# A change to a kernel

A Trainium2 kernel in raw Bass. Each change is traced through the code before it is run; then its result is given, and at the end why.

## The inputs

From the reference program:

~~~python
D_MODEL = 1024
BATCH = 1
SEQ = 2048
DEPTH = 1
DEC_BATCH = 8
DEC_SEQ = 16
PAST_LEN = 1024
CHUNK = 64
HG_HEADS = 4
HG_DK = 128
HG_DV = 128
HG_WIDTH = HG_HEADS * HG_DV
RW_HEADS = 8
RW_HEAD = 64
RW_WIDTH = RW_HEADS * RW_HEAD
MIX_WIDTH = HG_WIDTH + RW_WIDTH
HG_PROJ = 2 * HG_HEADS * HG_DK + 2 * HG_WIDTH
RW_PROJ = 3 * RW_WIDTH
IN_WIDTH = HG_PROJ + RW_PROJ
RW_DECAY_LORA = 64
RW_ICLR_LORA = 64
RW_VRES_LORA = 32
RW_GATE_LORA = 128
N_GROUPS = 4
EXPERTS_PER_GROUP = 8
N_EXPERTS = N_GROUPS * EXPERTS_PER_GROUP
TOP_K = 2
D_EXPERT = 512
MOE_BLOCK = 128
NORM_EPS = 1e-6
RW_GN_EPS = 64e-5
kernel_name = 'hybrid_hgrn2_rwkv7_hmoe_stream_step'
~~~

The reference program's inputs, by name, type and shape:

~~~text
x_prompt: float32 [1, 2048, 1024]
x_sample: float32 [8, 16, 1024]
state_hgrn: float32 [1, 8, 4, 128, 128]
state_rwkv: float32 [1, 8, 8, 64, 64]
state_shift: float32 [1, 8, 1024]
c_prompt: float32 [1, 1024]
c_sample: float32 [8, 1024]
w_ada: float32 [1, 1024, 6144]
b_ada: float32 [1, 6144]
norm_mix_w: float32 [1, 1024]
norm_ffn_w: float32 [1, 1024]
w_in: float32 [1, 1024, 3584]
w_out: float32 [1, 1024, 1024]
hg_lb_logits: float32 [1, 512]
hg_norm_w: float32 [1, 512]
rw_mu_proj: float32 [1, 1536]
rw_mu_lora: float32 [1, 3, 1024]
rw_w0: float32 [1, 512]
rw_w1: float32 [1, 1024, 64]
rw_w2: float32 [1, 64, 512]
rw_a0: float32 [1, 512]
rw_a1: float32 [1, 1024, 64]
rw_a2: float32 [1, 64, 512]
rw_g1: float32 [1, 1024, 128]
rw_g2: float32 [1, 128, 512]
rw_mu_vres: float32 [0, 1024]
rw_v0: float32 [0, 512]
rw_v1: float32 [0, 1024, 32]
rw_v2: float32 [0, 32, 512]
rw_kk: float32 [1, 512]
rw_ka: float32 [1, 512]
rw_rk: float32 [1, 8, 64]
rw_ln_w: float32 [1, 512]
rw_ln_b: float32 [1, 512]
router_g_w: float32 [1, 1024, 4]
router_g_b: float32 [1, 4]
router_e_w: float32 [1, 4, 1024, 8]
router_e_b: float32 [1, 4, 8]
w_gate: float32 [1, 32, 1024, 512]
w_up: float32 [1, 32, 1024, 512]
w_down: float32 [1, 32, 512, 1024]
final_norm_w: float32 [1024]
~~~

## The kernel

This version passes the check below. Parts that the changes do not touch are left out, as marked.

~~~python
from contextlib import ExitStack
import numpy as np
import concourse.bass as bass
from concourse import mybir
from concourse.bass import ds
F32 = mybir.dt.float32
I32 = mybir.dt.int32
U32 = mybir.dt.uint32
ALU = mybir.AluOpType
ACT = mybir.ActivationFunctionType
AX = mybir.AxisListType
D = 1024
KD = D // 128
SEQ = 2048
NSEQ, DEC = 8, 16
T = SEQ + NSEQ * DEC
NT = T // 128
PT = SEQ // 128
# ... lines 19 to 25 left out
NORM_EPS = 1e-6
# ... lines 27 to 37 left out
SHIFT1, SCALE1, GATE1, SHIFT2, SCALE2, GATE2 = range(6)
C_ID, C_CUM, C_ONES, C_HEAD, C_PAIR, C_PAIR_DEC, C_LEVEL, C_LEVEL_T = 0, 1, 2, 3, 4, 5, 6, 9
# ... lines 40 to 52 left out
def at(i, per, const):
    return const if i is None else i * per + const
# ... lines 55 to 60 left out
def project(nc, t, bonus, ends):
    names = []
    with ExitStack() as ctx:
        def sb(name, shape, dt=F32):
            return ctx.enter_context(nc.sbuf_tensor("pj_" + name, shape, dt))
        sems = {}
        def ev(name):
            if name not in sems:
                sems[name] = sem_of(nc, names, "pj_" + name)
            return sems[name]
# ... lines 71 to 87 left out
        ident = sb("ident", [128, 128])
# ... lines 89 to 94 left out
        bias = sb("bias", [128, 3, 512])
# ... lines 96 to 100 left out
        stat = sb("stat", [128, 2, 4])
        one = sb("one", [128, 1])
        spare = rk[:, :, :].rearrange("p a b -> p (a b)").rearrange("p (a n) -> p a n", n=D)
# ... lines 104 to 111 left out
        AR0, AR1, BK0, BK1, V, R, U, CS, E2, A, SQ, BN = [rk[:, n, :] for n in range(12)]
# ... lines 113 to 142 left out
        block = ctx.enter_context(nc.Block())
        @block.gpsimd
        def _(eng):
            w_in = t["w_in"][0].rearrange("(k p) n -> p k n", p=128)
            eng.memset(one[:, :], 1.0)
            eng.memset(cT[:, :, :], 0.0).then_inc(ev("cT_cleared"), 1)
            eng.wait_ge(ev("ada_seen"), 1)
            eng.dma_start(wt[:, :, :], w_in[:, :, COL_I:COL_I + 512]).then_inc(ev("wt_in"), 16)
            for n, name in enumerate(("rw_w1", "rw_a1", "rw_g1")):
                c0, cn = 64 * n, 64 if n < 2 else 128
                eng.dma_start(lora_w[:, :, c0:c0 + cn], t[name][0].rearrange("(k p) n -> p k n", p=128)).then_inc(ev("lora_in"), 16)
            for n in range(2 * KD):
                k, r = n % KD, 1 + n // KD
                if n >= 2:
                    eng.wait_ge(ev("ada_used"), n - 1)
                eng.dma_start(ada[:, n % 2, :], t["w_ada"][0, 128 * k:128 * k + 128, 2048 * r:2048 * r + 2048]).then_inc(ev(f"ada_in{n % 2}"), 16)
            eng.wait_ge(ev("ada_used"), 2 * KD)
            eng.wait_ge(ev("i_done"), NT)
            eng.dma_start(wt[:, :, :], w_in[:, :, COL_G:COL_G + 512]).then_inc(ev("wt_in"), 16)
            for c in range(4):
                for j, c0 in enumerate((COL_R, COL_K, COL_V, COL_Q, COL_F)):
                    if c:
                        eng.wait_ge(ev(("r_made", "k_made", "v_made", "q_made", "f_made")[j]), NG * c)
                    eng.dma_start(wc[:, j, :, :], w_in[:, :, c0 + 128 * c:c0 + 128 * c + 128]).then_inc(ev(f"wc_in{j}"), 16)
        @block.sync
        def _(eng):
# ... lines 169 to 252 left out
        def _(eng):
# ... lines 254 to 401 left out
        def _(eng):
# ... lines 403 to 474 left out
            for n, c, g in pairs():
                w, k0 = width(g), token(g)
                def scaled(out, bank, mu, name):
# ... lines 478 to 501 left out
                eng.activation(SQ[:, 0:w], BK1[:, 0:w], ACT.Square, scale=column("kk", c)).then_inc(ev("sq_made"), 1)
# ... lines 503 to 513 left out
                eng.activation(z[:, 0:w], z[:, 0:w], ACT.Exp, scale=-1.0).then_inc(ev("z_exp"), 1)
                eng.wait_ge(ev("z_exp"), n + 1)
                eng.activation(z[:, 0:w], z[:, 0:w], ACT.Ln, bias=one[:, :]).then_inc(ev("z_made"), 1)
                eng.wait_ge(ev("norm_read"), n + 1)
                eng.activation(SQ[:, 0:w], SQ[:, 0:w], ACT.Ln).then_inc(ev("norm_log"), 1)
# ... lines 519 to 521 left out
                eng.activation(AR0[:, 0:w], U[:, 0:w], ACT.Exp, scale=-DECAY).then_inc(ev("e_made"), 1)
                eng.wait_ge(ev("norm_log"), n + 1)
                eng.activation(SQ[:, 0:w], SQ[:, 0:w], ACT.Exp, scale=-0.5).then_inc(ev("rs_made"), 1)
                for s0 in range(0, N_LEVELS, 2):
                    eng.wait_ge(ev("d_apart"), 3 * n + s0 // 2 + 1)
                    ws = level_widths(g)[s0]
                    eng.activation(hk[:, s0:s0 + 2, 0:ws], hk[:, s0:s0 + 2, 0:ws], ACT.Exp).then_inc(ev("d_exp"), 1)
                eng.wait_ge(ev("kd_apart"), n + 1)
                eng.activation(hk[:, HK_B:HK_KD + 1, 0:w], hk[:, HK_B:HK_KD + 1, 0:w], ACT.Exp).then_inc(ev("b_exp"), 1)
        @block.vector
        def _(eng):
# ... lines 533 to 549 left out
            def keep_mod(r):
# ... lines 551 to 560 left out
                eng.tensor_tensor(mod[:, :], P[4][:, :], bias[:, r, :], ALU.add).then_inc(ev("mod_read"), 1)
# ... lines 562 to 566 left out
                eng.sem_inc(ev("mod_done"), 1)
            def norm(m):
                eng.wait_ge(ev("squared"), m + 1)
                eng.tensor_scalar(stat[:, m % 2, 1:2], stat[:, m % 2, 0:1], 1.0 / D, NORM_EPS, ALU.mult, ALU.add).then_inc(ev("var_ready"), 1)
                eng.wait_ge(ev("root_ready"), m + 1)
                eng.tensor_scalar(xn[:, m % 2, :], x[:, m % 2, :], stat[:, m % 2, 3:4], None, ALU.mult).then_inc(ev("xn_ready"), 1)
            def keep_h(m):
# ... lines 574 to 579 left out
                for a in range(2):
                    dst = hT_cols(m)[:, 4 * a:4 * a + 4, :].rearrange("p k (s t) -> p k s t", s=NSEQ)
                    scale, shift = [mod_T[:, :, 32 * (2 * kind + a) + 1:32 * (2 * kind + a) + 9].unsqueeze(3).to_broadcast([128, 4, NSEQ, DEC]) for kind in (1, 0)]
# ... lines 583 to 631 left out
            def keep_bonus(n, c, g):
                eng.wait_ge(ev("bonus_made"), n + 1)
                for odd in range(2):
                    tiles = [ck // 2 for ck in chunks(g) if ck % 2 == odd]
# ... lines 636 to 640 left out
            for n, c, g in pairs():
# ... lines 642 to 645 left out
                def mix(j, out, bank, scaled, done):
                    mu = prm[:, 4 * j + c:4 * j + c + 1]
                    eng.wait_ge(ev(scaled), n + 1)
# ... lines 649 to 656 left out
                    eng.scalar_tensor_tensor(out[:, 1:wp], bank[:, 0:wp - 1], mu, out[:, 1:wp], ALU.mult, ALU.add).then_inc(ev(done), 1)
# ... lines 658 to 681 left out
                for lv, ws in enumerate(level_widths(g)):
                    half = 1 << lv
                    src = B[:, 0:ws].rearrange("p (n a l) -> p n a l", a=2, l=half)
                    dst = hk[:, lv, 0:ws].rearrange("p (n a l) -> p n a l", a=2, l=half)
# ... lines 686 to 688 left out
                    if lv % 2:
                        settle()
                        eng.sem_inc(ev("d_apart"), 1)
# ... lines 692 to 696 left out
                eng.sem_inc(ev("kd_apart"), 1)
# ... lines 698 to 718 left out
                eng.sem_inc(ev("rk_ready"), 1)
# ... lines 720 to 733 left out
                eng.sem_inc(ev("hk_ready"), 1)
            keep_bonus(PAIRS - 1, 3, NG - 1)
    finish(nc, names)
def recur(nc, t, bonus, ends):
    names = []
    with ExitStack() as ctx:
        def sb(name, shape, dt=F32):
            return ctx.enter_context(nc.sbuf_tensor("re_" + name, shape, dt))
        sems = {}
        def ev(name):
            if name not in sems:
                sems[name] = sem_of(nc, names, "re_" + name)
            return sems[name]
# ... lines 747 to 767 left out
        S = sb("S", [128, 2, 4, 128])
# ... lines 769 to 789 left out
        P_X, P_Y, P_XT, P_S, P_ST, P_O = [ctx.enter_context(nc.psum_tensor(f"re_P{b}", [128, 512], F32)) for b in range(6)]
# ... lines 791 to 814 left out
        ident = const[:, C_ID, :]
        def before(f, per):
            return f * per
        block = ctx.enter_context(nc.Block())
        @block.sync
        def _(eng):
# ... lines 821 to 843 left out
            for n, name in enumerate(("rw_ln_w", "rw_ln_b")):
                eng.dma_start(rows[:, n, :], t[name].to_broadcast([128, 512])).then_inc(ev("rows_in"), 16)
# ... lines 846 to 866 left out
            eng.wait_ge(ev("sd_kept"), NSEQ)
# ... lines 868 to 873 left out
            eng.wait_ge(ev("s_out"), 32 + 16 * (1 + NSEQ))
# ... lines 875 to 877 left out
        def _(eng):
# ... lines 879 to 946 left out
            def y_out(b):
# ... lines 948 to 974 left out
            def make_y(f, lv):
# ... lines 976 to 985 left out
                ins.then_inc(ev("y_made"), 1)
# ... lines 987 to 1106 left out
            eng.wait_ge(ev("state_in"), 16 * (1 + NSEQ))
# ... lines 1108 to 1115 left out
            eng.wait_ge(ev("st_kept"), 2 * PT)
# ... lines 1117 to 1186 left out
        def _(eng):
# ... lines 1188 to 1211 left out
            for i in range(TAIL + 1):
# ... lines 1213 to 1221 left out
                if back:
                    eng.wait_ge(ev("o_made"), b + 1)
                    eng.activation(osq[:, :], P_O[:, :], ACT.Square).then_inc(ev("o_squared"), 1)
# ... lines 1225 to 1230 left out
                if back:
                    eng.wait_ge(ev("o_var"), b + 1)
                    eng.activation(hst[:, 1, :], hst[:, 1, :], ACT.Ln).then_inc(ev("o_log"), 1)
                    eng.wait_ge(ev("o_log"), b + 1)
                    eng.activation(hst[:, 1, :], hst[:, 1, :], ACT.Exp, scale=-0.5).then_inc(ev("o_root"), 1)
                for lv in range(2, levels(f)):
                    keep_xt(f, lv - 1)
                    if back and lv == 2:
                        eng.wait_ge(ev("y_centred"), b + 1)
                        eng.activation(ysq[:, :], yc[:, :], ACT.Square).then_inc(ev("y_squared"), 1)
                    if lv < levels(f) - 1:
                        keep_x(f, lv)
                    if back and lv == 3:
                        eng.wait_ge(ev("y_var"), b + 1)
                        eng.activation(rst[:, 2, :], rst[:, 1, :], ACT.Ln).then_inc(ev("y_log"), 1)
                        eng.wait_ge(ev("y_log"), b + 1)
                        eng.activation(rst[:, 2, :], rst[:, 2, :], ACT.Exp, scale=-0.5).then_inc(ev("y_root"), 1)
# ... lines 1248 to 1256 left out
            eng.activation(osq[:, :], P_O[:, :], ACT.Square).then_inc(ev("o_squared"), 1)
            eng.wait_ge(ev("as_made"), 2 * TAIL + 1)
            eng.copy(by_parity(G[:, :]), all_g(slice(0, 128))).then_inc(ev("g_kept"), 1)
            eng.wait_ge(ev("sa_made"), 2 * TAIL + 1)
            eng.wait_ge(ev("yo_made"), TAIL)
            eng.copy(by_parity(SA[:, :]), all_g(slice(0, 128))).then_inc(ev("sa_kept"), 1)
# ... lines 1263 to 1266 left out
            eng.activation(hst[:, 1, :], hst[:, 1, :], ACT.Ln).then_inc(ev("o_log"), 1)
            eng.wait_ge(ev("o_log"), TAIL + 1)
            eng.activation(hst[:, 1, :], hst[:, 1, :], ACT.Exp, scale=-0.5).then_inc(ev("o_root"), 1)
            eng.wait_ge(ev("y_centred"), TAIL + 1)
            eng.activation(ysq[:, :], yc[:, :], ACT.Square).then_inc(ev("y_squared"), 1)
            eng.wait_ge(ev("y_var"), TAIL + 1)
            eng.activation(rst[:, 2, :], rst[:, 1, :], ACT.Ln).then_inc(ev("y_log"), 1)
            eng.wait_ge(ev("y_log"), TAIL + 1)
            eng.activation(rst[:, 2, :], rst[:, 2, :], ACT.Exp, scale=-0.5).then_inc(ev("y_root"), 1)
# ... lines 1276 to 1279 left out
        def _(eng):
# ... lines 1281 to 1293 left out
            eng.sem_inc(ev("zeroed"), 1)
# ... lines 1295 to 1313 left out
            def update_st(b, c):
# ... lines 1315 to 1318 left out
                eng.tensor_tensor(ST[:, :, :], sum_[:, :, :], ends[:, 0, :, 2 * b + c:2 * b + c + 1].to_broadcast([128, 4, RW_N]), ALU.mult).then_inc(ev("st_kept"), 1)
                eng.wait_ge(ev("st_kept"), 2 * b + c + 1)
            def mask_products(f, n):
                eng.wait_ge(ev("product_made"), 4 * f + n + 1)
                bank = (P_S, P_X, P_Y, P_XT)[n]
                out = (LB[f % 2], MK)[n // 2][:, :, :, :].rearrange("p (m e) a b -> p e m (a b)", e=2)[:, n % 2, :, :]
                mask = const[:, C_PAIR if f < TAIL else C_PAIR_DEC, :].unsqueeze(1).to_broadcast([128, 4, 128])
                eng.tensor_tensor(out, heads(bank[:, :], 4), mask, ALU.mult).then_inc(ev("product_kept"), 1)
# ... lines 1327 to 1329 left out
            def mask_y(f, lv):
                last = lv == levels(f) - 1
                eng.wait_ge(ev("y_made"), before(f, 5) + lv)
                for g in range(2):
                    src = heads(P_Y[:, 256 * g:256 * g + 256], 4)
                    if lv == 1 or last:
                        out = Y1 if lv == 1 else Y3 if lv == 3 else Y5
                        eng.copy_predicated(out[:, 4 * g:4 * g + 4, :], level_mask(C_LEVEL_T, lv).bitcast(U32).unsqueeze(1).to_broadcast([128, 4, CH]), src).then_inc(ev("y_kept"), 1)
                    else:
                        eng.tensor_tensor(Y[:, 4 * g:4 * g + 4, :], src, level_mask(C_LEVEL_T, lv).unsqueeze(1).to_broadcast([128, 4, CH]), ALU.mult).then_inc(ev("y_kept"), 1)
            def mask_score(f, r):
# ... lines 1341 to 1344 left out
                for n in range(2 * r, min(2 * r + 2, levels(f) + 1)):
                    src = heads(P_S[:, 256 * (n % 2):256 * (n % 2) + 256], 4)
                    if n == 0:
                        eng.tensor_tensor(out, src, eye[:, :].unsqueeze(1).to_broadcast([128, 4, CH]), ALU.mult).then_inc(ev("scored"), 1)
                    else:
                        eng.wait_ge(ev("scored"), before(f, 7) + n)
                        eng.copy_predicated(out, level_mask(C_LEVEL, n - 1).bitcast(U32).unsqueeze(1).to_broadcast([128, 4, CH]), src).then_inc(ev("scored"), 1)
            def keep_xtf(f):
                eng.wait_ge(ev("xtf_made"), f + 1)
                for g in range(2):
                    eng.tensor_tensor(XTF[f % 2][:, 4 * g:4 * g + 4, :], heads(P_XT[:, 256 * g:256 * g + 256], 4),
                                      eye[:, :].unsqueeze(1).to_broadcast([128, 4, CH]), ALU.subtract).then_inc(ev("xtf_kept"), 1)
            def o_variance(b):
# ... lines 1358 to 1360 left out
                eng.tensor_scalar(hst[:, 1, :], hst[:, 0, :], 1.0 / 128, NORM_EPS, ALU.mult, ALU.add).then_inc(ev("o_var"), 1)
            def o_scale(b):
# ... lines 1363 to 1366 left out
                eng.tensor_tensor(heads(mix[p][:, 0:512], 4), heads(P_O[:, :], 4), hst[:, 1, :].unsqueeze(2).to_broadcast([128, 4, 128]), ALU.mult).then_inc(ev("o_scaled"), 1)
                eng.wait_ge(ev("o_scaled"), b + 1)
                step(eng.tensor_tensor(mix[p][:, 0:512], mix[p][:, 0:512], tmb[p][:, 1, :], ALU.mult))
            def y_centre(b):
                y8 = P_EO[:, :, 256:512].rearrange("p e (m v) -> p e m v", m=4)
                mean = rst[:, 0, :].rearrange("p (m e) -> p e m", e=2)
# ... lines 1373 to 1377 left out
                eng.tensor_tensor(by_parity(yc[:, :]), y8, mean.unsqueeze(3).to_broadcast([128, 2, 4, RW_N]), ALU.subtract).then_inc(ev("y_centred"), 1)
# ... lines 1379 to 1448 left out
            eng.sem_inc(ev("back_masked"), 1)
# ... lines 1450 to 1477 left out
N_GROUPS, PER_GROUP = 4, 8
N_EXPERTS = N_GROUPS * PER_GROUP
TOP_K = 2
D_EXPERT = 512
BLOCK = 64
MAX_BLOCKS = T * TOP_K // BLOCK + N_EXPERTS
N_KEPT = 12
PACK = 64
LOWEST = -3.0e38
def load_expert(eng, t, e, gate_up, down, loaded, matrices=range(3)):
# ... lines 1488 to 1490 left out
def merge(nc, t, expert, gates, wgu, wd, loaded):
    names = []
    with ExitStack() as ctx:
        def sb(name, shape, dt=F32):
            return ctx.enter_context(nc.sbuf_tensor("merge_" + name, shape, dt))
        sems = {}
        def ev(name):
            if name not in sems:
                sems[name] = sem_of(nc, names, "merge_" + name)
            return sems[name]
# ... lines 1501 to 1505 left out
        maps = sb("maps", [128, 2, 3, D])
        ident = sb("ident", [128, 128])
# ... lines 1508 to 1511 left out
        x1 = sb("x1", [128, 2, D])
        h2 = sb("h2", [128, 2, D])
        h2T = sb("h2T", [128, KD, 128])
        stat = sb("stat", [128, 4])
# ... lines 1516 to 1521 left out
        pick = sb("pick", [128, N_GROUPS, PER_GROUP])
# ... lines 1523 to 1528 left out
        block = ctx.enter_context(nc.Block())
        LOOP = (NT - 5) // 2
        def tiles(eng, body):
            body(None, 0)
            body(None, 1)
            with eng.Fori(0, LOOP) as i:
                body(i, 2)
                body(i, 3)
            for n in range(2 * LOOP + 2, NT):
                body(None, n)
        @block.sync
        def _(eng):
            def at_tile(i, n):
                return n * 128 if i is None else i * 256 + n * 128
            def load_m(i, n):
                if n >= 2:
                    eng.wait_ge(ev("m_turned"), at(i, 2, n - 1))
                eng.dma_start(m_in[:, n % 2, :], t["mix"][ds(at_tile(i, n), 128), :]).then_inc(ev(f"m_in{n % 2}"), 16)
# ... lines 1547 to 1552 left out
            def body(i, n):
                p = n % 2
                ahead = not (i is None and n + 2 > NT - 1)
                if ahead:
                    load_m(i, n + 2)
                eng.wait_ge(ev("x1_ready"), at(i, 2, n + 1))
                eng.dma_start(t["x1"][ds(at_tile(i, n), 128), :], x1[:, p, :]).then_inc(ev(f"x1_out{p}"), 16)
                if ahead:
                    load_x(i, n + 2)
                eng.wait_ge(ev("h2_ready"), at(i, 2, n + 1))
                eng.dma_start(t["h2"][ds(at_tile(i, n), 128), :], h2[:, p, :]).then_inc(ev(f"h2_out{p}"), 16)
                if i is None:
                    for e, matrix in {0: [(0, 0)], 1: [(0, 1)], NT - 3: [(0, 2), (1, 0)], NT - 2: [(1, 1)], NT - 1: [(1, 2)]}.get(n, []):
                        load_expert(eng, t, e, wgu[e], wd[e], loaded[e], [matrix])
            eng.dma_start(ident[:, :], t["const"][:, 0:128]).then_inc(ev("ident_in"), 16)
# ... lines 1568 to 1578 left out
            eng.dma_start(wr_bias[:, 0:N_GROUPS], t["router_g_b"].to_broadcast([128, N_GROUPS])).then_inc(ev("small_in"), 16)
            eng.dma_start(wr_bias[:, N_GROUPS:NR], t["router_e_b"].rearrange("a g e -> a (g e)").to_broadcast([128, N_EXPERTS])).then_inc(ev("small_in"), 16)
            eng.dma_start(iota[:, :], t["iota"][:, 0:N_EXPERTS]).then_inc(ev("small_in"), 16)
            for n, row in enumerate((GATE1, SCALE2, SHIFT2)):
                eng.dma_start(maps[:, 0, n, :], t["mods"][0:1, row * D:row * D + D].to_broadcast([128, D])).then_inc(ev("small_in"), 16)
                for s in range(NSEQ):
                    eng.dma_start(maps[DEC * s:DEC * s + DEC, 1, n, :],
                                  t["mods"][1 + s:2 + s, row * D:row * D + D].to_broadcast([DEC, D])).then_inc(ev("small_in"), 16)
# ... lines 1587 to 1591 left out
        def _(eng):
# ... lines 1593 to 1626 left out
            def body(i, n):
                out(i, n)
                if n:
                    turn_h(i, n - 1)
                if not (i is None and n + 2 > NT - 1):
                    turn_m(i, n + 2)
                if n:
                    logits(i, n - 1)
# ... lines 1635 to 1640 left out
        def _(eng):
            def keep_m(i, n):
                eng.wait_ge(ev("m_turned"), at(i, 2, n + 1))
                if n >= 2:
                    eng.wait_ge(ev("out_made"), at(i, 2, n - 1))
                for half in range(2):
                    eng.copy(mT[:, n % 2, 4 * half:4 * half + 4, :], PT0[:, 4 * half:4 * half + 4, :]).then_inc(ev("mT_kept"), 1)
            def keep_h(i, n):
                eng.wait_ge(ev("h2_turned"), at(i, 2, n + 1))
                if n:
                    eng.wait_ge(ev("logits_made"), at(i, 2, n))
                for half in range(2):
                    ins = eng.copy(h2T[:, 4 * half:4 * half + 4, :], PT1[:, 4 * half:4 * half + 4, :])
                ins.then_inc(ev("h2T_kept"), 1)
            def exponentials(i, n):
                eng.wait_ge(ev("ex_ready"), at(i, 2, n + 1))
                eng.activation(ex[:, 0:5], ex[:, 0:5], ACT.Exp).then_inc(ev("ex_made"), 1)
            def body(i, n):
                if n:
                    keep_h(i, n - 1)
                if not (i is None and n + 2 > NT - 1):
                    keep_m(i, n + 2)
                eng.wait_ge(ev("x1_ready"), at(i, 2, n + 1))
                if n >= 2:
                    eng.wait_ge(ev(f"h2_out{n % 2}"), at(i, 16, 16 * (n // 2)))
                    eng.wait_ge(ev("h2_turned"), at(i, 2, n - 1))
                eng.activation(h2[:, n % 2, :], x1[:, n % 2, :], ACT.Square, accum_out=stat[:, 0:1]).then_inc(ev("squared"), 1)
                eng.wait_ge(ev("var_ready"), at(i, 2, n + 1))
                eng.activation(stat[:, 2:3], stat[:, 1:2], ACT.Ln).then_inc(ev("var_log"), 1)
                eng.wait_ge(ev("var_log"), at(i, 2, n + 1))
                eng.activation(stat[:, 3:4], stat[:, 2:3], ACT.Exp, scale=-0.5).then_inc(ev("root_ready"), 1)
                if n:
                    exponentials(i, n - 1)
            eng.preload_act_table_set("natural_log_exp_and_others")
            keep_m(None, 0)
            keep_m(None, 1)
            tiles(eng, body)
            keep_h(None, NT - 1)
            exponentials(None, NT - 1)
        @block.vector
        def _(eng):
# ... lines 1682 to 1694 left out
            def norm(i, n):
# ... lines 1696 to 1700 left out
                eng.tensor_tensor(x1[:, p, :], PO[:, :, :].rearrange("p a b -> p (a b)"), m[:, 0, :], ALU.mult).then_inc(ev("out_read"), 1)
                eng.wait_ge(ev("out_read"), at(i, 2, n + 1))
                eng.wait_ge(ev(f"x_in{p}"), at(i, 16, 16 * (n // 2 + 1)))
                eng.tensor_tensor(x1[:, p, :], x1[:, p, :], x[:, p, :], ALU.add).then_inc(ev("x1_ready"), 1)
                eng.wait_ge(ev("squared"), at(i, 2, n + 1))
                eng.tensor_scalar(stat[:, 1:2], stat[:, 0:1], 1.0 / D, NORM_EPS, ALU.mult, ALU.add).then_inc(ev("var_ready"), 1)
# ... lines 1707 to 1752 left out
            def body(i, n):
                norm(i, n)
                if n:
                    route(i, n - 1)
                else:
                    restart()
# ... lines 1759 to 1763 left out
def experts(nc, t, expert, gates, wgu, wd, loaded):
    names = []
    with ExitStack() as ctx:
        def sb(name, shape, dt=F32):
            return ctx.enter_context(nc.sbuf_tensor("moe_" + name, shape, dt))
        sems = {}
        def ev(name):
            if name not in sems:
                sems[name] = sem_of(nc, names, "moe_" + name)
            return sems[name]
        NA = NT * TOP_K
# ... lines 1775 to 1778 left out
        tokens = sb("tokens", [128, NT, TOP_K])
        onehot = sb("onehot", [128, NT, TOP_K, N_EXPERTS])
# ... lines 1781 to 1786 left out
        dest_f = sb("dest_f", [128, NT, TOP_K])
        dest = sb("dest", [128, NT, TOP_K], I32)
# ... lines 1789 to 1792 left out
        is_block = sb("is_block", [128, NA, MAX_BLOCKS + 1])
        rows = sb("rows", [128, MAX_BLOCKS + 1], I32)
        row = sb("row", [128, 4], I32)
        share = sb("share", [128, 4])
        x1 = sb("x1", [128, N_KEPT, D])
        second_half = sb("second_half", [128, 1])
        xg = sb("xg", [128, 512])
        xT = sb("xT", [128, KD // 2, 128])
        sg = sb("sg", [128, 2, 128])
        hid = sb("hid", [128, 2, 128])
# ... lines 1803 to 1813 stand in the diff
            packed = eng.value_load(table[0:1, ds(i, 1)], min_val=0, max_val=PACK * PACK * (MAX_BLOCKS + 1) - 1)
            return packed // (PACK * PACK), packed // PACK % PACK, packed % PACK
        with nc.Block() as block:
            @block.sync
            def _(eng):
                for n, c in enumerate((C_ID, C_CUM, C_ONES)):
                    eng.dma_start(const[:, n, :], t["const"][:, 128 * c:128 * c + 128]).then_inc(ev("const_in"), 16)
                eng.dma_start(iota[:, :], t["iota"]).then_inc(ev("const_in"), 16)
                eng.dma_start(tokens[:, :, :].rearrange("p a b -> p (a b)"), t["token_ids"]).then_inc(ev("const_in"), 16)
                def load_pair(i):
                    before, first, second = blocks_of_pair(eng, i - 1)
                    for p in range(2):
                        done = before + first if p == 0 else before + first + second
                        eng.wait_ge(ev("gu_made"), done)
                        load_expert(eng, t, i * 2 + p, wgu[p], wd[p], loaded[p], range(2))
                        eng.wait_ge(ev("y_made"), done)
                        load_expert(eng, t, i * 2 + p, wgu[p], wd[p], loaded[p], range(2, 3))
                eng.wait_ge(ev("table_ready"), 1)
                with eng.Fori(1, 1 + N_KEPT) as i:
                    load_pair(i)
# ... lines 1834 to 1840 stand in the diff
                vstep = ev("vector_step")
                def step(ins):
                    nonlocal count
                    count += 1
                    ins.then_inc(vstep, 1)
                    eng.wait_ge(vstep, count)
                step(eng.memset(zeros[:, :], 0.0))
                step(eng.memset(carry[:, 0, :], 0.0))
                eng.wait_ge(ev("const_in"), 80)
                step(eng.tensor_tensor(onehot[:, :, :, :].rearrange("p a b e -> p (a b) e"), iota[:, 0:N_EXPERTS].unsqueeze(1).to_broadcast([128, NA, N_EXPERTS]),
                                       expert[:, :, :].rearrange("p a b -> p (a b)").unsqueeze(2).to_broadcast([128, NA, N_EXPERTS]), ALU.is_equal))
                step(eng.tensor_tensor(member[:, :, :], onehot[:, :, 0, :], onehot[:, :, 1, :], ALU.add))
                eng.sem_inc(ev("member_ready"), 1)
                eng.wait_ge(ev("counted"), 1)
                for n in range(NT):
                    src = PT[:, :, :].rearrange("p a b -> p (a b)")[:, 32 * n:32 * n + 32] if n < NT - 1 else PY[:, 0:32]
# ... lines 1857 to 1870 left out
                eng.sem_inc(ev("table_ready"), 1)
# ... lines 1872 to 1882 left out
                step(eng.scalar_tensor_tensor(place[:, :], block_f[:, :], -float(BLOCK), dest_f[:, :, :].rearrange("p a b -> p (a b)"),
                                              ALU.mult, ALU.add))
                for g in range(TOP_K):
                    a = slice(g * NT, g * NT + NT)
                    nb = MAX_BLOCKS + 1
                    step(eng.tensor_tensor(is_block[:, a, :], iota[:, 0:nb].unsqueeze(1).to_broadcast([128, NT, nb]),
                                           block_f[:, a].unsqueeze(2).to_broadcast([128, NT, nb]), ALU.is_equal))
                    step(eng.tensor_tensor(is_block[:, a, :], is_block[:, a, :],
                                           tokens[:, :, :].rearrange("p a b -> p (a b)")[:, a].unsqueeze(2).to_broadcast([128, NT, nb]), ALU.mult))
                    step(eng.tensor_tensor(is_place[:, a, :], iota[:, 0:BLOCK].unsqueeze(1).to_broadcast([128, NT, BLOCK]),
                                           place[:, a].unsqueeze(2).to_broadcast([128, NT, BLOCK]), ALU.is_equal))
                    eng.sem_inc(ev("places_ready"), 1)
                step(eng.tensor_scalar(second_half[:, :], const[:, 1, BLOCK - 1:BLOCK], -1.0, 1.0, ALU.mult, ALU.add))
                eng.wait_ge(ev("rows_made"), 1)
                step(eng.tensor_scalar(rows[:, :], PH[:, 0, 0:MAX_BLOCKS + 1], 2.0, second_half[:, :], ALU.mult, ALU.add))
                eng.sem_inc(ev("rows_ready"), 1)
                with eng.Fori(0, total(eng)) as g:
                    for j in range(2):
                        gate, up = PG[:, j, 0:128], PG[:, j, 128:256]
                        eng.wait_ge(ev("sigmoid_made"), g * 2 + (j + 1))
                        eng.tensor_tensor(sg[:, j, :], sg[:, j, :], gate, ALU.mult).then_inc(ev("silu_made"), 1)
                        eng.wait_ge(ev("silu_made"), g * 2 + (j + 1))
                        eng.tensor_tensor(hid[:, j, :], sg[:, j, :], up, ALU.mult).then_inc(ev("hid_ready"), 1)
                        eng.wait_ge(ev("h_turned"), g * 2 + (j + 1))
                        eng.tensor_copy(hT[:, j, :], PH[:, j, 0:128]).then_inc(ev("hT_kept"), 1)
# ... lines 1908 to 1913 stand in the diff
                with eng.Fori(total(eng), MAX_BLOCKS + 1) as g:
                    eng.dma_start(t["y_rows"][ds(g * BLOCK, BLOCK), :], zeros[:, :]).then_inc(ev("row_blocks"), 16)
                eng.wait_ge(ev("x_turned"), 1 + 1)
                eng.copy(xT[:, :, :], PT[:, :, :]).then_inc(ev("xT_kept"), 1)
                with eng.Fori(0, total(eng)) as g:
                    eng.wait_ge(ev("g_made"), g + 1)
                    eng.activation(sg[:, 0, :], PG[:, 0, 0:128], ACT.Sigmoid).then_inc(ev("sigmoid_made"), 1)
                    eng.wait_ge(ev("gu_made"), g + 1)
                    eng.activation(sg[:, 1, :], PG[:, 1, 0:128], ACT.Sigmoid).then_inc(ev("sigmoid_made"), 1)
                    eng.wait_ge(ev("x_turned"), g + 1 + 2)
                    eng.copy(xT[:, :, :], PT[:, :, :]).then_inc(ev("xT_kept"), 1)
                    eng.wait_ge(ev("y_kept"), g + 1 + 1)
# ... lines 1926 to 1936 stand in the diff
                    eng.wait_ge(ev("x_turned"), g + 1)
                    eng.tensor_copy(row[:, 0:1], rows[:, ds(g, 1)]).then_inc(ev("row_ready"), 1)
                    eng.wait_ge(ev("row_ready"), g + 1)
# ... lines 1940 to 1945 stand in the diff
                eng.wait_ge(ev("member_ready"), 1)
                for name in ("x_turned", "y_kept"):
                    eng.sem_inc(ev(name), 1)
                eng.sem_inc(ev("y_out"), 32)
                flat = member[:, :, :].rearrange("p a e -> p (a e)")
                eng.matmul(PG[:, 0, :], const[:, 1, :], flat[:, 0:512], start=True, stop=True)
                eng.matmul(PG[:, 1, 0:32], const[:, 1, :], flat[:, 512:544], start=True, stop=True)
                eng.matmul(PT[:, :, :].rearrange("p a b -> p (a b)"), const[:, 2, :], flat[:, 0:512], start=True, stop=True)
                eng.matmul(PY[:, 0:32], const[:, 2, :], flat[:, 512:544], start=True, stop=True).then_inc(ev("counted"), 1)
                for n in range(NA):
                    if n % NT == 0:
                        eng.wait_ge(ev("places_ready"), n // NT + 1)
                    for c in range(2):
                        ins = eng.matmul(PH[64 * c:64 * c + 64, 0, 0:MAX_BLOCKS + 1], is_place[:, n, :], is_block[:, n, :], start=(n == 0), stop=(n == NA - 1))
                ins.then_inc(ev("rows_made"), 1)
                eng.wait_ge(ev("rows_ready"), 1)
                def turn(g):
                    eng.wait_ge(ev("gathered"), g * 16 + 16)
                    for k in range(KD // 2):
                        ins = eng.transpose(PT[:, k, :], xg[:, 128 * k:128 * k + 128], ident)
                    ins.then_inc(ev("x_turned"), 1)
                def turn_hid(g, j):
                    eng.wait_ge(ev("hid_ready"), g * 2 + (j + 1))
                    eng.transpose(PH[:, j, 0:128], hid[:, j, :], ident).then_inc(ev("h_turned"), 1)
# ... lines 1970 to 1977 left out
                def down(p, j, c):
                    for n in range(2):
                        ins = eng.matmul(PY[64 * n:64 * n + 64, :], hT[:, j, 64 * c:64 * c + 64], wd[p][:, 2 * c + j, 512 * n:512 * n + 512],
# ... lines 1981 to 1983 left out
                with eng.Fori(0, N_EXPERTS // 2) as i:
                    before, first, second = blocks_of_pair(eng, i)
                    for p in range(2):
                        eng.wait_ge(loaded[p][0], i * 16 + 16)
                        eng.wait_ge(loaded[p][1], i * 16 + 16)
                        eng.sem_inc(ev("expert_begun"), 1)
                        with eng.Fori(0, (first, second)[p]) as b:
                            g = before + b if p == 0 else before + first + b
                            eng.wait_ge(ev("xT_kept"), g + 1)
# ... lines 1993 to 1997 left out
                            eng.wait_ge(ev("hT_kept"), g * 2 + 1)
                            eng.wait_ge(ev("y_kept"), g + 1)
                            down(p, 0, 0)
                            turn_hid(g, 1)
                            down(p, 0, 1)
                            eng.wait_ge(ev("hT_kept"), g * 2 + 2)
# ... lines 2004 to 2113 stand in the diff
        project(nc, t, bonus, ends)
        recur(nc, t, bonus, ends)
    with nc.sbuf_tensor("expert", [128, NT, TOP_K], F32) as expert, nc.sbuf_tensor("gates", [128, NT, TOP_K], F32) as gates:
        with ExitStack() as ctx:
            wgu = [ctx.enter_context(nc.sbuf_tensor(f"wgu{p}", [128, 2, KD, D_EXPERT], F32)) for p in range(2)]
            wd = [ctx.enter_context(nc.sbuf_tensor(f"wd{p}", [128, D_EXPERT // 128, D], F32)) for p in range(2)]
            loaded = [[nc.alloc_semaphore(f"{name}_in{p}") for name in ("w_gate", "w_up", "w_down")] for p in range(2)]
            merge(nc, t, expert, gates, wgu, wd, loaded)
            experts(nc, t, expert, gates, wgu, wd, loaded)
SCRATCH = {
    "mods": ((1 + NSEQ, ADA), F32),
# ... lines 2125 to 2127 left out
    "mix": ((T, D), F32),
    "x1": ((T, D), F32),
    "h2": ((T, D), F32),
    "y_rows": (((MAX_BLOCKS + 1) * BLOCK, D), F32),
}
OUTPUTS = [
    ("y_prompt", (1, SEQ, D)), ("y_sample", (NSEQ, DEC, D)),
    ("new_hgrn_p", (1, 1, HG_HEADS, 128, 128)), ("new_rwkv_p", (1, 1, RW_HEADS, RW_N, RW_N)), ("shift_p", (1, 1, D)),
    ("new_hgrn_s", (1, NSEQ, HG_HEADS, 128, 128)), ("new_rwkv_s", (1, NSEQ, RW_HEADS, RW_N, RW_N)), ("shift_s", (1, NSEQ, D)),
# ... lines 2137 to 2170 left out
~~~

## The check

Each version is built for the chip and then run in the instruction-level simulator with its race detector on. The run must end, and the outputs must be finite and agree with the reference within bounds. A version can fail by a data race, a semaphore race, a deadlock, NaN or inf, wrong values, a read of memory that it has not written, or a refusal by the build. The simulator fills memory that was never written with NaN and refuses most reads of bytes that still belong to an earlier tile.

## Change 1, to the kernel above

~~~diff
--- before.py
+++ after.py
@@ -1803,11 +1803,21 @@
         hT = sb("hT", [128, 2, 128])
         y = sb("y", [128, 512])
         zeros = sb("zeros", [BLOCK, D])
-        PT = ctx.enter_context(nc.psum_tensor("moe_PT", [128, KD // 2, 128], F32))
+        PTY = ctx.enter_context(nc.psum_tensor("moe_PTY", [128, 2, 512], F32))
         PG = ctx.enter_context(nc.psum_tensor("moe_PG", [128, 2, 512], F32))
         PH = ctx.enter_context(nc.psum_tensor("moe_PH", [128, 2, 512], F32))
-        PY = ctx.enter_context(nc.psum_tensor("moe_PY", [128, 512], F32))
+        PT = PTY[:, 0, :].rearrange("p (a b) -> p a b", b=128)
+        PY = PTY[:, 1, :]
         ident = const[:, 0, :]
+        N_PICK = 6
+        maps = is_block[:, :, :].rearrange("p a b -> p (a b)")[:, 0:3 * D].rearrange("p (a n) -> p a n", a=3)
+        spare = [wgu[p][:, a, 2 * k:2 * k + 2, :].rearrange("p k n -> p (k n)") for p in range(2) for a in range(2) for k in range(KD // 2)]
+        pick = [spare[2 * n:2 * n + 2] for n in range(N_PICK)]
+        out, squares = spare[2 * N_PICK:2 * N_PICK + 3], spare[2 * N_PICK + 3]
+        xs = [x1[:, n, :] if n < N_KEPT else wd[(n - N_KEPT) // 4][:, (n - N_KEPT) % 4, :] for n in range(NT)]
+        mean = sb("mean", [128, 3, 4])
+        eps = sb("eps", [128, 1])
+        sums = [bank[:, :, :].rearrange("p a n -> p (a n)") for bank in (PTY, PG, PH)]
         def total(eng):
             return eng.value_load(table[0:1, N_EXPERTS // 2:N_EXPERTS // 2 + 1], min_val=N_EXPERTS, max_val=MAX_BLOCKS)
         def blocks_of_pair(eng, i):
@@ -1834,7 +1844,21 @@
                     eng.dma_start(x1[:, ds(i - 1, 1), :].rearrange("p a n -> p (a n)"), t["x1"][ds(i * 128 - 128, 128), :]).then_inc(ev("x1_in"), 16)
                 with eng.Fori(1 + N_KEPT, N_EXPERTS // 2) as i:
                     load_pair(i)
+                eng.wait_ge(ev("rows_made"), 1)
+                eng.dma_start(maps[:, 0, :], t["mods"][0:1, GATE2 * D:GATE2 * D + D].to_broadcast([128, D])).then_inc(ev("maps_in"), 16)
+                eng.dma_start(maps[:, 2, :], t["final_norm_w"].rearrange("(o n) -> o n", o=1).to_broadcast([128, D])).then_inc(ev("maps_in"), 16)
+                for s in range(NSEQ):
+                    eng.dma_start(maps[DEC * s:DEC * s + DEC, 1, :], t["mods"][1 + s:2 + s, GATE2 * D:GATE2 * D + D].to_broadcast([DEC, D])).then_inc(ev("sample_map_in"), 16)
                 eng.wait_ge(ev("x1_in"), 16 * N_KEPT)
+                eng.wait_ge(ev("y_made"), total(eng))
+                for n in range(N_KEPT, NT):
+                    eng.dma_start(xs[n], t["x1"][128 * n:128 * n + 128, :]).then_inc(ev("rest_in"), 16)
+                for n in range(NT):
+                    eng.wait_ge(ev("final_ready"), n + 1)
+                    dst = t["y_prompt"][0, 128 * n:128 * n + 128, :] if n < NT - 1 else t["y_sample"].rearrange("b t d -> (b t) d")
+                    eng.dma_start(dst, out[n % 3]).then_inc(ev(f"out{n % 3}"), 16)
+                for p in range(3):
+                    eng.wait_ge(ev(f"out{p}"), 16 * len(range(p, NT, 3)))
             @block.vector
             def _(eng):
                 count = 0
@@ -1908,6 +1932,24 @@
                     eng.wait_ge(ev("y_made"), g + 1)
                     eng.wait_ge(ev("y_out"), g * 32 + 32)
                     eng.tensor_copy(y[:, :], PY[:, :]).then_inc(ev("y_kept"), 1)
+                def normalise(n):
+                    eng.wait_ge(ev("final_root"), n + 1)
+                    if n >= 3:
+                        eng.wait_ge(ev(f"out{n % 3}"), 16 * (n // 3))
+                    eng.scalar_tensor_tensor(out[n % 3], sums[n % 3], mean[:, n % 3, 2:3], maps[:, 2, :], ALU.mult, ALU.mult).then_inc(ev("final_ready"), 1)
+                eng.wait_ge(ev("maps_in"), 32)
+                for n in range(NT):
+                    a, b = pick[n % N_PICK]
+                    eng.wait_ge(ev("scaled"), n + 1)
+                    eng.scalar_tensor_tensor(a, b, gates[:, n, 1:2], a, ALU.mult, ALU.add).then_inc(ev("rows_summed"), 1)
+                    eng.wait_ge(ev("rows_summed"), n + 1)
+                    if n == NT - 1:
+                        eng.wait_ge(ev("sample_map_in"), 16 * NSEQ)
+                    eng.tensor_tensor(a, a, maps[:, n // (NT - 1), :], ALU.mult).then_inc(ev("rows_gated"), 1)
+                    if n >= 2:
+                        normalise(n - 2)
+                normalise(NT - 2)
+                normalise(NT - 1)
             @block.scalar
             def _(eng):
                 eng.wait_ge(ev("table_ready"), 1)
@@ -1926,11 +1968,33 @@
                     for n in range(2):
                         eng.dma_start(t["y_rows"][ds(g * BLOCK, BLOCK), 512 * n:512 * n + 512], y[64 * n:64 * n + 64, :]).then_inc(ev("y_out"), 16)
                     eng.sem_inc(ev("row_blocks"), 16)
-                eng.wait_ge(ev("y_out"), total(eng) * 32 + 32)
+                n_blocks = total(eng)
+                eng.wait_ge(ev("xT_kept"), n_blocks + 1)
+                eng.wait_ge(ev("y_out"), n_blocks * 32 + 32)
+                eng.wait_ge(ev("row_blocks"), 16 * (MAX_BLOCKS + 1))
                 eng.sem_inc(ev("all_stored"), 1)
-                eng.wait_ge(ev("row_blocks"), 16 * (MAX_BLOCKS + 1))
+                eng.preload_act_table_set("natural_log_exp_and_others")
+                def scale(n):
+                    eng.wait_ge(ev(f"picked{n % N_PICK}"), 32 * (n // N_PICK + 1))
+                    a = pick[n % N_PICK][0]
+                    eng.activation(a, a, ACT.Copy, scale=gates[:, n, 0:1]).then_inc(ev("scaled"), 1)
+                eng.wait_ge(ev("eps_ready"), 1)
+                scale(0)
+                for n in range(NT):
+                    if n + 1 < NT:
+                        scale(n + 1)
+                    m = mean[:, n % 3, :]
+                    eng.wait_ge(ev("sum_ready"), n + 1)
+                    if n >= 3:
+                        eng.wait_ge(ev("final_ready"), n - 2)
+                    eng.activation(squares, sums[n % 3], ACT.Square, accum_out=m[:, 0:1]).then_inc(ev("final_squared"), 1)
+                    eng.wait_ge(ev("final_squared"), n + 1)
+                    eng.activation(m[:, 1:2], m[:, 0:1], ACT.Ln, scale=1.0 / D, bias=eps[:, :]).then_inc(ev("final_log"), 1)
+                    eng.wait_ge(ev("final_log"), n + 1)
+                    eng.activation(m[:, 2:3], m[:, 1:2], ACT.Exp, scale=-0.5).then_inc(ev("final_root"), 1)
             @block.gpsimd
             def _(eng):
+                eng.memset(eps[:, :], NORM_EPS).then_inc(ev("eps_ready"), 1)
                 eng.wait_ge(ev("rows_ready"), 1)
                 n_blocks = total(eng)
                 with eng.Fori(0, n_blocks + 1) as g:
@@ -1940,6 +2004,15 @@
                     eng.sem_inc(ev("gather_begun"), 1)
                     eng.indirect_dma_start(xg[:, :], None, t["h2"].rearrange("t (h c) -> (t h) c", h=2), bass.IndirectOffsetOnAxis(ap=row[:, 0:1], axis=0)).then_inc(ev("gathered"), 16)
                 eng.wait_ge(ev("gathered"), n_blocks * 16 + 16)
+                eng.wait_ge(ev("all_stored"), 1)
+                eng.sem_inc(ev("pick_begun"), 1)
+                for n in range(NT):
+                    if n >= N_PICK:
+                        eng.wait_ge(ev("sum_ready"), n - N_PICK + 1)
+                    for j in range(TOP_K):
+                        eng.indirect_dma_start(pick[n % N_PICK][j], None, t["y_rows"][:, :], bass.IndirectOffsetOnAxis(ap=dest[:, n, j:j + 1], axis=0)).then_inc(ev(f"picked{n % N_PICK}"), 16)
+                for p in range(N_PICK):
+                    eng.wait_ge(ev(f"picked{p}"), 32 * len(range(p, NT, N_PICK)))
             @block.tensor
             def _(eng):
                 eng.wait_ge(ev("const_in"), 80)
@@ -2004,110 +2077,21 @@
                             down(p, 1, 0)
                             down(p, 1, 1).then_inc(ev("y_made"), 1)
                             eng.nop()
-        maps = wgu[0][:, 0, 0:4, :].rearrange("p k n -> p (k n)").rearrange("p (a n) -> p a n", a=2)
-        final = wgu[0][:, 1, 0:2, :].rearrange("p k n -> p (k n)")
-        pick = [[wgu[1][:, n, 2 * j:2 * j + 2, :].rearrange("p k n -> p (k n)") for j in range(2)] for n in range(2)]
-        xr = [wgu[1][:, n, 4:6, :].rearrange("p k n -> p (k n)") for n in range(2)]
-        out = [wgu[1][:, n, 6:8, :].rearrange("p k n -> p (k n)") for n in range(2)]
-        stat = dest_f
-        with nc.Block() as block:
-            LOOP = (N_KEPT - 2) // 2
-            def tiles(eng, body):
-                body(None, 0)
-                body(None, 1)
-                with eng.Fori(0, LOOP) as i:
-                    body(i, 2)
-                    body(i, 3)
-                for n in range(2 * LOOP + 2, NT):
-                    body(None, n)
-            def x1_of(i, n):
-                if i is None:
-                    return x1[:, n, :] if n < N_KEPT else xr[n % 2]
-                return x1[:, ds(i * 2 + n, 1), :].rearrange("p a n -> p (a n)")
-            @block.sync
-            def _(eng):
-                eng.dma_start(maps[:, 0, :], t["mods"][0:1, GATE2 * D:GATE2 * D + D].to_broadcast([128, D])).then_inc(ev("maps_in"), 16)
-                for s in range(NSEQ):
-                    eng.dma_start(maps[DEC * s:DEC * s + DEC, 1, :], t["mods"][1 + s:2 + s, GATE2 * D:GATE2 * D + D].to_broadcast([DEC, D])).then_inc(ev("maps_in"), 16)
-                eng.dma_start(final, t["final_norm_w"].rearrange("(o n) -> o n", o=1).to_broadcast([128, D])).then_inc(ev("maps_in"), 16)
-                for n in range(N_KEPT, NT):
-                    if n >= N_KEPT + 2:
-                        eng.wait_ge(ev("xr_used"), n - 1)
-                    eng.dma_start(xr[n % 2], t["x1"][128 * n:128 * n + 128, :]).then_inc(ev(f"xr_in{n % 2}"), 16)
-            @block.gpsimd
-            def _(eng):
-                def body(i, n):
-                    p = n % 2
-                    tile = n if i is None else i * 2 + n
-                    if n >= 2:
-                        eng.wait_ge(ev("sum_ready"), at(i, 2, n - 1))
-                        eng.wait_ge(ev(f"picked{p}"), at(i, 32, 32 * (n // 2)))
-                        eng.sem_inc(ev("buffers_free"), 1)
-                    eng.tensor_copy(row[:, 2 * p:2 * p + 2], dest[:, ds(tile, 1), :].rearrange("p a b -> p (a b)")).then_inc(ev("pick_ready"), 1)
-                    eng.wait_ge(ev("pick_ready"), at(i, 2, n + 1))
-                    eng.sem_inc(ev("pick_begun"), 1)
-                    for j in range(TOP_K):
-                        eng.indirect_dma_start(pick[p][j], None, t["y_rows"][:, :], bass.IndirectOffsetOnAxis(ap=row[:, 2 * p + j:2 * p + j + 1], axis=0)).then_inc(ev(f"picked{p}"), 16)
-                    eng.tensor_copy(share[:, 2 * p:2 * p + 2], gates[:, ds(tile, 1), :].rearrange("p a b -> p (a b)")).then_inc(ev("share_ready"), 1)
-                tiles(eng, body)
-                for p in range(2):
-                    eng.wait_ge(ev(f"picked{p}"), 32 * ((NT + 1 - p) // 2))
-            @block.scalar
-            def _(eng):
-                def store(i, n):
-                    k = n * 128 if i is None else i * 256 + n * 128
-                    eng.wait_ge(ev("final_ready"), at(i, 2, n + 1))
-                    if i is None and n == NT - 1:
-                        dst = t["y_sample"].rearrange("b t d -> (b t) d")
-                    else:
-                        dst = t["y_prompt"][0, ds(k, 128), :]
-                    eng.dma_start(dst, out[n % 2]).then_inc(ev(f"out{n % 2}"), 16)
-                def body(i, n):
-                    p = n % 2
-                    eng.wait_ge(ev(f"picked{p}"), at(i, 32, 32 * (n // 2 + 1)))
-                    eng.wait_ge(ev("share_ready"), at(i, 2, n + 1))
-                    eng.activation(pick[p][0], pick[p][0], ACT.Copy, scale=share[:, 2 * p:2 * p + 1]).then_inc(ev("scaled"), 1)
-                    eng.wait_ge(ev("sum_ready"), at(i, 2, n + 1))
-                    if n >= 2:
-                        eng.wait_ge(ev(f"out{p}"), at(i, 16, 16 * (n // 2)))
-                    eng.activation(out[p], x1_of(i, n), ACT.Square, accum_out=stat[:, 0, 0:1]).then_inc(ev("final_squared"), 1)
-                    if n:
-                        store(i, n - 1)
-                    eng.wait_ge(ev("final_var"), at(i, 2, n + 1))
-                    eng.activation(stat[:, 1, 0:1], stat[:, 0, 1:2], ACT.Ln).then_inc(ev("final_log"), 1)
-                    eng.wait_ge(ev("final_log"), at(i, 2, n + 1))
-                    eng.activation(stat[:, 1, 1:2], stat[:, 1, 0:1], ACT.Exp, scale=-0.5).then_inc(ev("final_root"), 1)
-                eng.preload_act_table_set("natural_log_exp_and_others")
-                tiles(eng, body)
-                store(None, NT - 1)
-                for p in range(2):
-                    eng.wait_ge(ev(f"out{p}"), 16 * ((NT + 1 - p) // 2))
-            @block.vector
-            def _(eng):
-                eng.wait_ge(ev("maps_in"), 16 * (2 + NSEQ))
-                def normalise(i, n):
-                    eng.wait_ge(ev("final_root"), at(i, 2, n + 1))
-                    eng.scalar_tensor_tensor(out[n % 2], x1_of(i, n), stat[:, 1, 1:2], final, ALU.mult, ALU.mult).then_inc(ev("final_ready"), 1)
-                    eng.wait_ge(ev("final_ready"), at(i, 2, n + 1))
-                    eng.sem_inc(ev("xr_used"), 1)
-                def body(i, n):
-                    p = n % 2
-                    a, b = pick[p]
-                    xs = x1_of(i, n)
-                    eng.wait_ge(ev("scaled"), at(i, 2, n + 1))
-                    eng.scalar_tensor_tensor(a, b, share[:, 2 * p + 1:2 * p + 2], a, ALU.mult, ALU.add).then_inc(ev("rows_summed"), 1)
-                    eng.wait_ge(ev("rows_summed"), at(i, 2, n + 1))
-                    eng.tensor_tensor(a, a, maps[:, 1 if i is None and n == NT - 1 else 0, :], ALU.mult).then_inc(ev("rows_gated"), 1)
-                    eng.wait_ge(ev("rows_gated"), at(i, 2, n + 1))
-                    if i is None and n >= N_KEPT:
-                        eng.wait_ge(ev(f"xr_in{p}"), 16 * ((n - N_KEPT) // 2 + 1))
-                    eng.tensor_tensor(xs, xs, a, ALU.add).then_inc(ev("sum_ready"), 1)
-                    if n:
-                        normalise(i, n - 1)
-                    eng.wait_ge(ev("final_squared"), at(i, 2, n + 1))
-                    eng.tensor_scalar(stat[:, 0, 1:2], stat[:, 0, 0:1], 1.0 / D, NORM_EPS, ALU.mult, ALU.add).then_inc(ev("final_var"), 1)
-                tiles(eng, body)
-                normalise(None, NT - 1)
+                eng.wait_ge(ev("all_stored"), 1)
+                eng.wait_ge(ev("x1_in"), 16 * N_KEPT)
+                for n in range(NT):
+                    if n == N_KEPT:
+                        eng.wait_ge(ev("rest_in"), 16 * (NT - N_KEPT))
+                    if n >= 3:
+                        eng.wait_ge(ev("final_ready"), n - 2)
+                    for h in range(2):
+                        o = slice(512 * h, 512 * h + 512)
+                        eng.matmul(sums[n % 3][:, o], ident, xs[n][:, o], start=True, stop=False)
+                    eng.wait_ge(ev("rows_gated"), n + 1)
+                    for h in range(2):
+                        o = slice(512 * h, 512 * h + 512)
+                        ins = eng.matmul(sums[n % 3][:, o], ident, pick[n % N_PICK][0][:, o], start=False, stop=True)
+                    ins.then_inc(ev("sum_ready"), 1)
     finish(nc, names)
 def program(nc, t):
     with nc.sbuf_tensor("bonus", [128, NT, 8], F32) as bonus, nc.sbuf_tensor("ends", [128, 2, 4, N_ENDS], F32) as ends:
~~~

### Trace

1. The hunks in order.
 - Allocations: `PT` and `PY` become views of one `moe_PTY` [128,2,512]. `PG` and `PH` stay. New views are `maps` over `is_block`, sixteen `spare` slots over `wgu`, `pick`, `out`, `squares`, `xs` over `x1` and `wd`, and `sums` over three PSUM pairs. New tensors are `mean` and `eps`.
 - Sync: loads `maps` after `rows_made`, loads tiles 12 to 16 of x1 into `wd` after `y_made`, and stores outputs.
 - Vector: adds `normalise` and a loop that sums and gates rows.
 - Scalar: adds a wait on `xT_kept`, moves the `row_blocks` wait above `all_stored`, and adds scaling and root work.
 - GpSimd: adds the `eps` memset and the gathers, with `picked0` to `picked5`.
 - Tensor: the second block goes. Identity matmuls add x1 and the gated rows in `sums`.

2. PSUM. Before: 1+2+2+1 = 6 banks. After: 2+2+2 = 6. `PTY[:, 0, :]` is 512 fp32, which is one 2 KiB bank, and `PTY[:, 1, :]` is the next. `PT[:, k, :]`, `PT[:, :, :].rearrange(...)` and `PY[64 * n:64 * n + 64, :]` keep their shapes. SBUF grows by 48 B for `mean` and 4 B for `eps`, so no sum is needed.

3. Overlay sizes. `is_block` holds NA = 34 times MAX_BLOCKS+1. MAX_BLOCKS = 2176*2/64+32 = 100, so it holds 34*101 = 3434 elements, and `0:3 * D` needs 3072. `spare` has 2*2*4 = 16 slots of 1024. `pick` takes 0 to 11, `out` 12 to 14, `squares` 15, with no overlap. `xs[12..15]` is `wd[0][:, 0..3]` and `xs[16]` is `wd[1][:, 0]`, each 1024 wide.

4. Does the `maps` load overwrite live `is_block` data? Sync has `eng.wait_ge(ev("rows_made"), 1)`. That increment sits on the last matmul reading `is_place` and `is_block`, and the Trainium skill's tensor engine page states that matmuls complete in program order. The vector writes precede `places_ready`, on which those matmuls wait. Vector reads the maps after `maps_in` 32 (two DMAs, full sum), and map 1 only at n = 16, after `sample_map_in` 128 (eight DMAs over 16 partitions each). 16//16 = 1 selects that row and 15//16 = 0 the prompt row. Closed.

5. Are the `wgu` slots free when gathered rows land? GpSimd waits `all_stored`. Scalar raises that after `y_out` reaches total*32+32: 32 from the tensor's initial `sem_inc` and 32 per block. Each store follows `y_kept`, which follows `y_made` on the block's last `down`. All gate and up matmuls are earlier in the tensor queue. The weight loads themselves were met by the tensor's `loaded[p][0]` and `loaded[p][1]` waits. `squares` and `out` are written only after `sum_ready` and `final_root`, which follow the same event. Closed.

6. Is `wd` free for `rest_in`? Sync waits `y_made` at `total(eng)`. It is raised once per block by `down(p, 1, 1).then_inc(ev("y_made"), 1)`, so the last value is total and every read of `wd` has finished. The wait on `loaded[p][2]` is left out; the diff leaves that part unchanged. The tensor reads `xs[12]` after `rest_in` 80, the full sum of five DMAs. `xs[0..11]` are covered by `x1_in` 192.

7. Are all y rows in DRAM before a gather? `row_blocks` gets 16 per real block from `sem_inc` and 16 per zero block. With total = 80 that is 1280 + 21*16 = 1616 = 16*101. The wait now stands before `all_stored`, which matters since no block boundary remains. Full `y_out` covers the real blocks. Closed by the moved line.

8. Are the PSUM banks idle when the tensor starts the sums? The last reader of bank `PT` is scalar's copy. `x_turned` reaches 1 + (total+1) with the extra turned gather, and the copy raises `xT_kept` to total+1, exactly what scalar waits for. `PY` is read before `y_kept`. `PG` is read through `hid_ready` and `PH` through `hT_kept` 2*total, both ahead of the last `y_made`. The tensor waits `all_stored`, so all are ordered.

9. Accumulation. For n = 0, `start=True` writes h = 0 and h = 1 into separate banks of PTY. After `rows_gated` 1, the `start=False` matmuls add over the same columns. No other start touches those banks in between, and `first_mm` clears only its own bank. Each output is 512 fp32. Identity times fp32 is legal beside the other fp32 matmuls here.

10. Rotation of `sums`. n = 1 uses PG and n = 2 uses PH. n = 3 uses PTY again after `final_ready` 1, raised by `normalise(0)`, itself after `final_root` 1, so scalar's Square has also read. n = 16 uses PG after `final_ready` 14, which is `normalise(13)`, slot 1. Scalar on n, vector on n-2 and tensor on n+1 at first look collide in one slot, since n+1 and n-2 are congruent mod 3. The tensor's wait for n+1 is `final_ready` n-1, which is precisely `normalise(n-2)` finished. No bank conflict.

11. `mean` slots follow the same turn: scalar at n = 3 waits `final_ready` 1 before writing slot 0. Square, Ln and Exp are chained by `final_squared` and `final_log`. Ln with scale 1/D and bias `eps` gives log(mean square + 1e-6), and Exp at -0.5 the inverse root, as before. `eps` is written by GpSimd and scalar waits `eps_ready`.

12. `pick` rotation. At n = 6 GpSimd waits `sum_ready` 1, so the tensor has read `pick[0][0]` and vector `pick[0][1]`. `scale(6)` waits `picked0` 64; the first 32 had been met before `sum_ready` 1 was possible, so no mixed increments meet it. n = 16 uses slot 4 after `sum_ready` 11 and `scale(16)` waits 96: tiles 4, 10, 16. The final waits are 96 for slots 0 to 4 and 64 for slot 5.

13. The gather at n = 6 follows a wait directly, where the old code put a `sem_inc` between. Could the offsets be stale? They come from `dest`, finished by vector before its block loop and hence before `all_stored`; `pick_begun` follows that wait. The later wait protects only the destination. `dest[:, n, j:j + 1]` is a [128,1] column, as `row` gave. `gates[:, n, 0:1]` and `gates[:, n, 1:2]` match the two removed `share` columns.

14. Deadlock. Vector at n needs `scaled` n+1, made by scalar in turn n-1 before it waits `sum_ready` n. Turn n-2 of scalar needs only `rows_gated` n-1. `normalise(n-2)` needs `final_root` n-1, from that turn. Tensor n needs `normalise(n-3)`, made in vector's turn n-1. `scale(6)` in turn 5 needs `sum_ready` 1 only. Vector's first wait, `maps_in`, depends on sync's expert loads, which depend on block work done before. At n = 3, `normalise` waits `out0` 16, which sync issues after `final_ready` 1. No cycle.

15. Output stores: `out0` gets tiles 0, 3, ..., 15, six of them, and `len(range(0,17,3))` = 6. `out1` has 6 and `out2` 5. Each reuse waits for the previous store in full. Vector's `scalar_tensor_tensor` has one PSUM tensor and one SBUF tensor, which is legal. GpSimd touches no PSUM.

16. Weighing. No race, cycle or wrong index was found. The riskiest access is the tensor's write into PTY, where scalar's last surplus `PT` copy could still be reading; `eng.wait_ge(ev("xT_kept"), n_blocks + 1)` before `all_stored` closes it. The forecast is a pass, with residual doubt for builder behaviour around the gathers.

Verdict before the run: it passes the check (chance of passing: 86 in 100).

### Result

The version passed the check. It also gave the right result on a Trainium2 chip.

## Why change 1 passed

A near version failed with a data race:

~~~text
PsumBankConflict: PSUM bank conflict (core 0): PE WRITE(moe_PTY) and the earlier Activation READ(moe_PTY) both use PSUM bank 0, partitions 0-31, and nothing orders them: the earlier instruction is Activation instruction #1808 and engine PE is only synchronized with Activation instructions through #1807.
Prior Instruction I-20660 : ACT TensorCopy wait:S[moe_x_turned]>=R[Activation_tmp_20657] out=[dt.float32@moe_xT_set:[[512, 128], [1, 512]]] in=[dt.float32@moe_PTY_set:[[1024, 128], [1, 512]]]  update:S[moe_xT_kept]++1
[cut]
~~~

From that version to this one:

~~~diff
--- before.py
+++ after.py
@@ -1969,5 +1969,7 @@
                         eng.dma_start(t["y_rows"][ds(g * BLOCK, BLOCK), 512 * n:512 * n + 512], y[64 * n:64 * n + 64, :]).then_inc(ev("y_out"), 16)
                     eng.sem_inc(ev("row_blocks"), 16)
-                eng.wait_ge(ev("y_out"), total(eng) * 32 + 32)
+                n_blocks = total(eng)
+                eng.wait_ge(ev("xT_kept"), n_blocks + 1)
+                eng.wait_ge(ev("y_out"), n_blocks * 32 + 32)
                 eng.wait_ge(ev("row_blocks"), 16 * (MAX_BLOCKS + 1))
                 eng.sem_inc(ev("all_stored"), 1)
~~~

The weakest place is PSUM bank 0. `PT` is now half of `moe_PTY`, and `sums[0]` covers the same bank, so the tensor's first identity matmul overwrites what scalar's `eng.copy(xT[:, :, :], PT[:, :, :])` reads. There are total+1 such copies: one before the loop and one per block. The block matmuls wait `eng.wait_ge(ev("xT_kept"), g + 1)` with g at most total-1, hence only up to total. The surplus copy is covered by no wait of the tensor's. The stores behind `y_out` do not depend on it either.

`eng.wait_ge(ev("xT_kept"), n_blocks + 1)` before `eng.sem_inc(ev("all_stored"), 1)` makes that copy complete before the tensor passes `all_stored`. The near version lacks the wait. Its message names exactly this pair: `PE WRITE(moe_PTY)` against the `moe_xT` copy, instruction #1808, with PE synchronised only through #1807.

The deciding rule is in the message: both use one bank and partitions and nothing orders them. The Trainium skill's PSUM page agrees on the hazard, and adds that a standalone increment by the sequencer does not show that earlier engine work has completed. In the kernel before the change, `PT` had its own tensor and the printed final phase used no PSUM.

The trace in hindsight. The forecast was right. Step 8 decided it: it counted the copy's `xT_kept` total+1 and tied it to the wait before `all_stored`; step 16 named the same access as the riskiest.

Step 14 is false in "Turn n-2 of scalar needs only `rows_gated` n-1": that turn also runs `scale(n-1)`, which waits `picked`, and from turn 3 on it waits `final_ready` n-4. Those come from earlier gathers and earlier vector turns, so no cycle follows.

Step 13's claim that vector finished `dest` before its block loop rests on left-out lines, as do part of steps 6 and 8 (the `loaded[p][2]` wait, the calls of `turn`). The pass settles the doubt about the gathers in step 16 for the simulator, and the correct run on the chip supports it there.

To carry over. When a change makes a PSUM bank serve a later phase on another engine without a block boundary between, count every read of the old use, the surplus trip included, and check that a completion wait covers the last one before the new write.
